# A change to a kernel

A Trainium2 kernel in raw Bass. Each change is traced through the code before it is run; then its result is given, and at the end why.

## The inputs

From the reference program:

~~~python
D_MODEL = 1024
BATCH = 1
SEQ = 512
DEPTH = 2
DEC_BATCH = 1
DEC_SEQ = 32
PAST_LEN = 1024
CHUNK = 64
Q_BLOCK = 128
MLA_HEADS = 8
MLA_D_NOPE = 64
MLA_D_ROPE = 32
MLA_D_V = 64
MLA_Q_RANK = 256
MLA_KV_RANK = 256
MLA_SCALE = (MLA_D_NOPE + MLA_D_ROPE) ** -0.5
ROPE_THETA = 10000.0
MASK_VALUE = -1e30
HG_HEADS = 4
HG_DK = 128
HG_DV = 128
LB_TINY = 1e-30
CM_CHUNK = 128
CM_GROUPS = 4
CM_WIDTH = 512
CM_GROUP_DIM = CM_WIDTH // CM_GROUPS
D_FF = -(-8 * D_MODEL // (3 * 256)) * 256
ALPHA = (2 * DEPTH) ** 0.25
BETA = (8 * DEPTH) ** -0.25
EPS = 1e-5
SPLIT_SIZES = (MLA_Q_RANK, MLA_KV_RANK, MLA_D_ROPE,
               HG_HEADS * HG_DK, HG_HEADS * HG_DK, HG_HEADS * HG_DV, HG_HEADS * HG_DV,
               CM_WIDTH, CM_WIDTH, D_MODEL, D_MODEL, D_MODEL)
D_IN = sum(SPLIT_SIZES)
kernel_name = "hybrid_mla_hgrn2_chunkmlp_stream_step"
~~~

The reference program's inputs, by name, type and shape:

~~~text
x_prompt: float32 [1, 512, 1024]
x_sample: float32 [1, 32, 1024]
cache_mla_ckv: float32 [2, 1, 1024, 256]
cache_mla_krope: float32 [2, 1, 1024, 32]
state_hgrn: float32 [2, 1, 4, 128, 128]
emb_ln_g: float32 [1024]
emb_ln_b: float32 [1024]
w_in: float32 [2, 1024, 6688]
q_norm_g: float32 [2, 256]
w_uq: float32 [2, 256, 768]
w_uk: float32 [2, 256, 8, 64]
kv_norm_g: float32 [2, 256]
w_uv: float32 [2, 256, 8, 64]
hg_lb: float32 [2, 512]
hg_norm_g: float32 [2, 4, 128]
cm_ln_g: float32 [2, 512]
cm_ln_b: float32 [2, 512]
cm_ws: float32 [2, 4, 128, 128]
cm_bs: float32 [2, 4, 128]
w_pa: float32 [2, 512, 1024]
w_pb: float32 [2, 512, 1024]
w_pc: float32 [2, 512, 1024]
w_o: float32 [2, 1024, 1024]
ln1_g: float32 [2, 1024]
ln1_b: float32 [2, 1024]
w_up: float32 [2, 1024, 5632]
w_down: float32 [2, 2816, 1024]
ln2_g: float32 [2, 1024]
ln2_b: float32 [2, 1024]
~~~

## The kernel

This version passes the check below. Parts that the changes do not touch are left out, as marked.

~~~python
from contextlib import ExitStack
import itertools
import numpy as np
import concourse.bass as bass
from concourse import mybir
F32 = mybir.dt.float32
F32R = mybir.dt.float32r
BF16 = mybir.dt.bfloat16
U8 = mybir.dt.uint8
ALU = mybir.AluOpType
ACT = mybir.ActivationFunctionType
AX = mybir.AxisListType
P = 128
DEPTH, D = 2, 1024
NP, NS = 512, 32
T = NP + NS
HALF = T // 2
PAST = 1024
KD = D // P
QR, KVR, ROPE, NOPE, HEADS, DV = 256, 256, 32, 64, 8, 64
QD = NOPE + ROPE
# ... lines 22 to 28 left out
POOL_LO = (1, 3, 5)
LEVELS = [1, 2, 4, 8, 16, 32, 64]
C_CKV, C_KR, C_HQ = QR, QR + KVR, QR + KVR + ROPE
C_HF, C_HI, C_HG, C_CU, C_CV, C_GATE = (C_HQ + 512 * i for i in range(1, 7))
# ... lines 33 to 38 stand in the diff
    units = [(0, None, 0)]
    for r in range(4):
        units += [(None, 2 * r, 0), (None, 2 * r, 1), (None, 2 * r + 1, 0)]
        units += [(r + 1, None, 0)] if r < 3 else []
        units += [(None, 2 * r + 1, 1)]
    return units
MB_UNITS = merge_b_units()
def unit_mb(u):
# ... lines 47 to 54 stand in the diff
        pair, c, part = unit_mb(n)
        if pair is not None:
            slots += [("query", n, 0, 4), ("query", n, 1, 4), ("keys", n, 0, 2)]
        else:
# ... lines 59 to 62 left out
    def at_slot(r, i):
        return next(j for j, slot in enumerate(slots) if slot[:3] == ("part", U_MB + 1 + 5 * r, 0)) + i
# ... lines 65 to 70 left out
    for r in range(4):
        rows_at = {}
        for i in range(8):
# ... lines 74 to 77 left out
            other("ACT", ends[first] + DUE["exp"], "exp", e)
            other("DVE", ends[first] + DUE["norm"], "norm", e)
            rows_at[i] = later(first, ROWS_LATER)
            tensor(rows_at[i], "rows", e)
            other("DVE", ends[rows_at[i]] + DUE["rows_out"], "rows_out", e)
        for c in range(4):
            slot = later(rows_at[2 * c + 1], VALUES_LATER)
            tensor(slot, "values", 4 * r + c)
            other("ACT", ends[slot] + DUE["heads_out"], "heads_out", 4 * r + c)
        slot = at_slot(r, 2)
        tensor(slot, "latent_q", r)
        other("ACT", ends[slot] + DUE["ql_out"], "ql_out", r)
        slot = at_slot(r, -5) if r else 2
        tensor(slot, "w_uk", r)
        other("ACT", ends[slot] + DUE["ukT_out"], "ukT_out", r)
# ... lines 93 to 99 stand in the diff
        if kind == "query":
            other("ACT", end + DUE["q_out"], "q_out", pair, k)
            other("DVE", end + DUE["rope"], "rope", pair, k)
            other("DVE", end + DUE["turn"], "turn", pair, k)
        elif kind == "keys":
            other("ACT", end + DUE["k_out"], "k_out", n, pair)
            if pair == 0:
                other("ACT", end + DUE["yb"], "yb_hi")
                other("DVE", end + DUE["yb"], "yb_lo")
        elif k == (3 if part else 7):
            if part:
                other("DVE", end + DUE["merge"], "merge", n, c)
            else:
                other("ACT", end + DUE["tanh"], "tanh", n, c)
# ... lines 114 to 158 left out
    for j, (kind, n, k) in enumerate(slots):
# ... lines 160 to 198 left out
def program(nc, A, OUT, ctx):
    def sb(name, shape, dt=F32):
        return ctx.enter_context(nc.sbuf_tensor(name, shape, dt))
# ... lines 202 to 226 left out
    def at_off(name, off, shape, dt=F32):
# ... lines 228 to 240 left out
    ckvh, ckvl = at_off("ckvh", 26112, [P, 2, T], F32R), at_off("ckvl", 30464, [P, 2, T], F32R)
# ... lines 242 to 248 left out
    S = at_off("S", 101376, [P, 2, HH, P])
# ... lines 250 to 256 left out
    krT = at_off("krT", 114176, [P, T])
# ... lines 258 to 260 left out
    qp, kp = at_off("qp", 51712, [P, 2, T]), at_off("kp", 60416, [P, 2, T])
# ... lines 262 to 266 left out
    qlat, qrs = at_off("qlat", 116352, [P, 2, HEADS * NS]), at_off("qrs", 118400, [P, HEADS * NS])
# ... lines 268 to 276 left out
    ring = ctx.enter_context(nc.psum_tensor("ring", [P, 2048], F32))
    bank = [ring[:, 512 * i:512 * i + 512] for i in range(4)]
    PER = {
        "w_hi": UNITS, "w_lo": UNITS, "w_used": UNITS,
# ... lines 281 to 284 left out
    for n in range(UNITS + 2):
        two = U_MB <= n < U_MA and unit_mb(n)[0] is not None
        count[n % RAW] += 32 if two else 16
        LOAD_AT.append(count[n % RAW])
# ... lines 289 to 296 stand in the diff
        "res_a": 8, "res_b": 8, "res_s": 16,
        "xu_col_hi": 1, "xu_col_lo": 1, "xu_hi": KD, "xu_lo": KD, "ln_r": 1, "ln_m": 1,
        "x_prod": KD, "x_norm": KD, "x_res": KD,
        "vec_load": 16 * 7, "cm_load": 16 * 4, "lb_done": 2,
# ... lines 301 to 304 left out
        "s_load": 16, "s_out": 32, "h_sq": 5, "h_rstd": 5, "h_stat": 3, "h_og": 5, "h_y": 2, "yb_hi": 4, "yb_lo": 4,
        "lat_sq": 2, "lat_stat": 4, "lat_rstd": 2, "lat_done": 2, "kr_done": 1,
        "lat_hi": 2, "lat_lo": 2, "ktm_out": 16 * 4,
        "q_tile": 8, "q_nope": 8, "q_rope": 8, "q_turned": 8, "uv_copy": 2, "uk_copy": 4, "ql_rope": 8,
        "a_max": 32, "a_bias": 32, "a_inv": 32, "a_prob": 32,
        "c_load": 32, "c_new": 3, "s_fill": 3, "s_fill2": 1, "s_max": 2, "s_bias": 2, "s_exp": 2, "s_inv": 2, "s_prob": 2,
# ... lines 311 to 326 left out
    def inc(name, times=1):
        if first_layer[0]:
            used[name] = used.get(name, 0) + times
        return S_(name), (16 if name in DMA_SEMS else 1)
    def at(name, layer, k):
        assert k + BEFORE.get(name, 0) > 0 or isinstance(layer, int) and layer > 0, name
        return S_(name), layer * PER[name] + (k + BEFORE.get(name, 0))
    def x_split(layer, k):
        which, k = k // KD, k % KD
        mine = [j for j in range(KD) if (j in POOL_LO) == (k in POOL_LO)]
        return at("x_lo_pool" if k in POOL_LO else "x_lo_dve", layer, len(mine) * which + mine.index(k) + 1)
# ... lines 338 to 344 stand in the diff
    BEFORE.update({"x_hi": KD, "x_lo_pool": len(POOL_LO), "x_lo_dve": KD - len(POOL_LO)})
    PRIMED = {"vector": ("tile_free0", "tile_free1", "w_lo", "cv_var", "cv_norm", "h_lo"), "tensor": ("w_used",)}
    for names in PRIMED.values():
# ... lines 348 to 351 left out
    def tile_view(t):
        return acc[t % 2][:, :].rearrange("p (b c) -> p b c", b=2)[:, :, 0:HALF]
    def flat_view(t):
        return acc[t % 2][:, 0:T].rearrange("p (b c) -> p b c", b=2)
    def wide_group(name):
        b = group_at[name] % 4
        return ring[:, 512 * b:512 * b + T].rearrange("p (b c) -> p b c", b=2)
    def mean_view(which):
        if which:
            return tile_view(tile_at["mean1"])
        b = group_at["mean00"] % 4
        return ring[:, 512 * b:512 * b + 1024].rearrange("p (b c) -> p b c", b=2)[:, :, 0:HALF]
    def up_view(t):
        return acc[t % 2][:, 2:1022].rearrange("p (b c) -> p b c", b=2)[:, :, 0:HALF]
# ... lines 366 to 369 left out
    def two(ap):
        return ap.rearrange("p (b c) -> p b c", b=2)
    def tile_freed(name, layer, i=0, per=0):
        t = tile_at[name]
        return at(f"tile_free{t % 2}", layer, t // 2 + 1 + (per // 2) * i)
    def tile_free(name, times=1):
        return inc(f"tile_free{tile_at[name] % 2}", times)
    def group_ready(name, layer):
        return at("group_ready", layer, group_at[name] + 1)
    def group_freed(name, layer):
        g = group_at[name]
        return at(f"group_free{g % 4}", layer, g // 4 + 1)
    def group_free(name):
        return inc(f"group_free{group_at[name] % 4}")
# ... lines 384 to 411 left out
    def passed(eng, name):
        eng.sem_inc(S_(f"{name}_passed"), 1)
# ... lines 414 to 429 left out
        def load(l, n, dst, src, i=0, per=0, first=True):
# ... lines 431 to 500 left out
    def _(pe):
        ngroup = [0]
        ntile = [0]
        def group(name, layer, pro=False):
            g = ngroup[0]
            ngroup[0] += 1
            group_at[name] = g
            if not (pro and g < 4):
                if pro:
                    pe.wait_ge(S_(f"group_free{g % 4}"), g // 4)
                else:
                    pe.wait_ge(*at(f"group_free{g % 4}", layer, g // 4))
            return bank[g % 4]
        def tile(name, layer, i=0, per=0):
            t = ntile[0]
            ntile[0] += 1
            tile_at[name] = t
            pe.wait_ge(*at(f"tile_free{t % 2}", layer, t // 2 + (per // 2) * i))
            return acc[t % 2]
        def unit_ready(layer, n, i=0, per=0):
# ... lines 521 to 528 left out
        def wide(dst, n, ks, hi, lo, k0=0, start=True, stop=True, kw=P, off=0, col=0, ready=None):
            w1, w2 = whi[n % 2], wlo[n % 2]
            last = None
            for a in range(ks):
                if ready:
                    pe.wait_ge(*ready(a))
                c = off + a * kw + col
                for q, (w, x) in enumerate(((w1, hi), (w1, lo), (w2, hi))):
                    for b in range(2):
                        last = pe.matmul(dst[:, b * 512:b * 512 + HALF], w[:, c:c + P],
                                         x[:, k0 + a, b * HALF:(b + 1) * HALF],
                                         start=start and a == 0 and q == 0, stop=stop and a == ks - 1 and q == 2)
            return last
        def token_major(layer, first, name):
            dsts = None
            for n in range(4):
# ... lines 545 to 559 left out
                last.then_inc(*inc("w_used"))
        def proj(layer, n, name):
            unit_ready(layer, n)
            dst = tile(name, layer)
            wide(dst, n, KD, xh, xl).then_inc(*inc("w_used"))
# ... lines 565 to 589 left out
        def mix(layer, c):
            g = group(f"mix{c}", layer)
            pe.wait_ge(*at("cv_done", layer, c + 1))
            if c == 0:
                for k in range(4):
                    pe.wait_ge(*group_freed(f"ws{k}", layer))
# ... lines 596 to 603 left out
        def tree_level(layer, v):
            if v == 0:
                pe.wait_ge(*tile_freed("hq3", layer))
# ... lines 607 to 639 left out
        def chunk_out(layer, c):
            g = group(f"o{c}", layer)
            w, q0 = (P, c * P) if c < 4 else (NS, NP)
            if c == 0:
                for k in range(4):
                    pe.wait_ge(*group_freed(f"tree7_{k}", layer))
            if c == 4:
                pe.wait_ge(*at("s_load", layer, 16))
            elif c > 0:
                pe.wait_ge(*group_freed(f"st{c - 1}", layer))
# ... lines 650 to 657 left out
        def chunk_state(layer, c):
            g = group(f"st{c}", layer)
            pe.wait_ge(*group_freed(f"kt{c}", layer))
# ... lines 661 to 698 left out
        def latents_to_rows(layer):
# ... lines 700 to 706 left out
            pe.wait_ge(*at("kr_done", layer, 1))
            g = group("krtm", layer)
            passed(pe, "pe")
            for c in range(5):
                t0 = c * P if c < 4 else T - P
                last = pe.transpose(g[:, c * P:(c + 1) * P - (P - ROPE)] if c < 4 else g[:, ROPE:2 * ROPE],
                                    krT[64:96, t0:t0 + P], ident[64:96, 64:96])
            last.then_inc(*inc("group_ready"))
        def head_queries(layer, n, r, j):
            if j == 0:
                unit_ready(layer, n)
                if r == 0:
                    pe.wait_ge(*at("lat_lo", layer, 2))
# ... lines 720 to 727 stand in the diff
            for k in range(2):
                last = pe.transpose(g[:, k * P:(k + 1) * P], ukf[:, k, :], ident)
            last.then_inc(*inc("group_ready"))
        def latent_q(layer, r):
            g = group(f"ql{r}", layer)
            pe.wait_ge(*group_freed(f"ukT{r}", layer))
            pe.wait_ge(*at("q_nope", layer, 2 * r + 2))
            for k in range(2):
                for j in range(2):
                    c = (2 * k + j) * NS
                    last = pe.matmul(g[:, c:c + NS], ukT[0:NOPE, j, k * P:(k + 1) * P], qp[0:NOPE, j, NP:T], start=True, stop=True)
            last.then_inc(*inc("group_ready"))
        def scores(layer, e):
            h, c = head_chunk(e)
# ... lines 742 to 751 stand in the diff
            g = group(f"t{e}", layer)
            pe.wait_ge(*at("a_prob", layer, e + 1))
            nk = (head_chunk(e)[1] + 1) * P
# ... lines 755 to 757 left out
        def attend(layer, p):
            r, c = divmod(p, 4)
            g = group(f"a{p}", layer)
            for j in range(2):
                pe.wait_ge(*group_freed(f"t{2 * p + j}", layer))
# ... lines 763 to 782 left out
        def sample_scores(layer, e):
            if e == 0:
                pe.wait_ge(*group_freed("ql3", layer))
                pe.wait_ge(*at("ql_rope", layer, 8))
                pe.wait_ge(*group_freed("crT1", layer))
                pe.wait_ge(*at("c_new", layer, 3))
            for c in range(3):
# ... lines 790 to 794 left out
                pe.matmul(g[:, 0:n], qrs[:, e * P:(e + 1) * P], krTs[:, ks], start=False, stop=True).then_inc(*inc("group_ready"))
# ... lines 796 to 803 left out
        def sample_values(layer, e):
            g = group(f"sol{e}", layer)
            for c in range(3):
                pe.wait_ge(*group_freed(f"st{e}_{c}T", layer))
# ... lines 808 to 812 left out
        def sample_heads(layer, e):
            g = group(f"sa{e}", layer)
            pe.wait_ge(*group_freed(f"sol{e}", layer))
# ... lines 816 to 821 left out
        def early_mean(layer, which, name):
            pe.wait_ge(*tile_freed(name, layer))
            for b in range(2):
                g = group(f"early{which}{b}", layer)
                pe.matmul(g[:, 0:HALF], ones_v, y[:, 0, b * HALF:(b + 1) * HALF], start=True, stop=True).then_inc(*inc("group_ready"))
# ... lines 827 to 844 left out
        def first_norm_mean(layer, b):
            g = group(f"mean0{b}", layer)
            pe.matmul(g[:, 0:HALF], ones_d, ysum[:, b * HALF:(b + 1) * HALF], start=True, stop=True).then_inc(*inc("group_ready"))
# ... lines 848 to 936 left out
        for name in PRIMED["tensor"]:
            pe.sem_inc(S_(name), 1)
        for l in layers():
# ... lines 940 to 957 left out
            for c in range(8):
# ... lines 959 to 965 left out
                wide(dst, n, 4, ych, ycl).then_inc(*inc("w_used"))
# ... lines 967 to 973 left out
            def with_steps(n, count, k0, dst, start, stop, steps):
                for k in range(count):
                    last = wide(dst, n, 1, xh, xl, k0=k0 + k, off=k * P, start=start and k == 0, stop=stop and k == count - 1)
                    if k == count - 1:
                        last.then_inc(*inc("w_used"))
# ... lines 979 to 1003 left out
            for n in range(2):
# ... lines 1005 to 1014 left out
                last.then_inc(*inc("w_used"))
            pe.wait_ge(*used_unit(l, U_UV + 1))
            pe.sem_inc(*inc("group_ready"))
# ... lines 1018 to 1021 left out
            for step, *arg in merge_b_order("PE"):
# ... lines 1023 to 1027 left out
                elif step == "part":
# ... lines 1029 to 1037 left out
                    if k == count - 1:
                        last.then_inc(*inc("w_used"))
# ... lines 1040 to 1049 left out
            for step, *arg in merge_a_order("PE"):
                if step == "part":
# ... lines 1052 to 1060 left out
                    if k == count - 1:
                        last.then_inc(*inc("w_used"))
# ... lines 1063 to 1117 left out
            with pe.Fori(1, KF // 2) as i:
                for j in range(4):
# ... lines 1120 to 1123 left out
                    last.then_inc(*inc("w_used", KF // 2 - 1))
            ntile[0] = t0 + 2 * KF
            for c in range(8):
                for j, (k0, kn) in enumerate(DOWN):
# ... lines 1128 to 1131 left out
                    if c == 0:
                        pe.wait_ge(*at("h_lo", l, k0 + kn))
                    wide(dst, n, kn, hh, hl, k0=k0, start=j == 0, stop=j == 2).then_inc(*inc("w_used"))
# ... lines 1135 to 1145 left out
    def _(act):
        def copy(dst, src):
            return act.activation(dst, src, ACT.Copy)
        def loaded(l, n, i=0, per=0):
            act.wait_ge(S_(f"load{n % RAW}"), l * PER[f"load{n % RAW}"] + (LOAD_AT[n] + 4 * per * i))
        def slot_free(l, n, i=0, per=0):
            act.wait_ge(*at("w_used", l, max(n - 1, 0) + per * i))
# ... lines 1153 to 1177 left out
        def next_hi(l, n):
            if n in (U_KR, U_KR + 1):
                hi_rope_key(l, n)
            elif U_MC <= n < U_CKV:
                hi_part(l, n, width=SLOT if (n - U_MC) % 2 == 0 else 4 * P)
            elif n in (U_UV, U_UV + 1):
                loaded(l, n)
                copy(uvr[:, n - U_UV, :], raw[n % RAW][:, 0:512]).then_inc(*inc("uv_copy"))
                hi_part(l, n, width=512)
            elif U_MB <= n < U_MA:
                pair, c, part = unit_mb(n)
                if pair is not None:
                    hi_pair(l, n, pair)
                else:
                    hi_part(l, n, width=SLOT if part == 0 else 4 * P)
            elif U_MA <= n < U_WO:
                hi_part(l, n, width=4 * P if unit_ma(n)[1] else SLOT)
            elif U_DN <= n < UNITS:
                hi_part(l, n, width=DOWN[(n - U_DN) % 3][1] * P)
            else:
                hi_part(l, n)
        def gate(l, name, n, k):
            act.wait_ge(*used_unit(l, n))
            if k >= 2:
                act.wait_ge(*tile_freed(f"p{name}{k - 2}", l))
            act.activation(two(gs[:, k % 2, :]), tile_view(tile_at[f"g{name}{k}"]), ACT.Sigmoid).then_inc(*tile_free(f"g{name}{k}"))
        def early_mean(l, which):
            for b in range(2):
                act.wait_ge(*group_ready(f"early{which}{b}", l))
                copy((gs[:, 0, :] if which else tmp[:, :])[:, b * HALF:(b + 1) * HALF], gbank(f"early{which}{b}")[:, 0:HALF]).then_inc(*group_free(f"early{which}{b}"))
# ... lines 1208 to 1221 left out
        def last_square(l, name):
            act.activation(small[:, 80:81], eps, ACT.Sqrt)
            act.wait_ge(*tile_freed(name, l))
# ... lines 1225 to 1228 left out
        def first_norm(l):
# ... lines 1230 to 1234 left out
            copy(two(rs[:, :]), wide_group("rstd0")).then_inc(*inc("ln_r"))
            act.wait_ge(*at("ln_r", l, 1))
            act.sem_inc(*group_free("rstd0"))
            act.sem_inc(*group_free("rest0"))
# ... lines 1239 to 1242 left out
        def rows_out(i):
# ... lines 1244 to 1257 left out
        def second_norm(l):
# ... lines 1259 to 1262 left out
            copy(two(tmp[:, :]), mean_view(1)).then_inc(*tile_free("mean1"))
# ... lines 1264 to 1301 left out
        for l in layers():
            for n in range(1, 4):
                next_hi(l, n + 1)
            for c in range(5):
# ... lines 1306 to 1308 left out
                else:
                    act.wait_ge(*used_unit(l, 3))
                    act.activation(vcm[:, c, :], acc[tile_at["cv4"] % 2][:, 0:512], ACT.Gelu).then_inc(*tile_free("cv4"))
            for k in range(4):
                next_hi(l, U_CU + k + 1)
                act.wait_ge(*used_unit(l, U_CU + k))
                act.activation(two(u[:, k, :]), tile_view(tile_at[f"cu{k}"]), ACT.Gelu).then_inc(*tile_free(f"cu{k}"))
# ... lines 1316 to 1320 left out
            for c in range(5):
# ... lines 1322 to 1324 left out
                else:
                    act.wait_ge(*used_unit(l, U_HI + 3))
                    copy(vhi[:, c, :], acc[tile_at["hi4"] % 2][:, 0:512]).then_inc(*tile_free("hi4"))
            for k in range(4):
# ... lines 1329 to 1331 left out
                act.activation(two(F[:, k, :]), tv, ACT.Sigmoid).then_inc(*inc("f_sig"))
                act.activation(two(K[:, k, :]), tv, ACT.Sigmoid, scale=-1.0).then_inc(*tile_free(f"hf{k}"))
            for k in range(4):
                next_hi(l, U_HQ + k + 1)
                act.wait_ge(*used_unit(l, U_HQ + k))
                copy(two(Q[:, k, :]), tile_view(tile_at[f"hq{k}"])).then_inc(*tile_free(f"hq{k}"))
            for k in range(4):
                next_hi(l, U_HG + k + 1)
                act.wait_ge(*used_unit(l, U_HG + k))
                act.activation(two(og[:, k, :]), tile_view(tile_at[f"hg{k}"]), ACT.Sigmoid).then_inc(*inc("og_sig"))
# ... lines 1342 to 1359 left out
            def latent_out(n, t, name, k):
                act.wait_ge(*used_unit(l, n))
                copy(two(t[:, k, :]), tile_view(tile_at[f"{name}{k}"])).then_inc(*tile_free(f"{name}{k}"))
            def latent_squares(which, t, name):
                for k in range(2):
                    act.wait_ge(*tile_freed(f"{name}{k}", l))
# ... lines 1366 to 1368 left out
            def latent_std(which):
                act.wait_ge(*at("lat_stat", l, 2 * which + 1))
                act.activation(small[:, L_STD + 5 * which:L_STD + 5 * which + 5], acc[tile_at[f"latn{which}"] % 2][:, 0:5],
                               ACT.Sqrt, bias=eps).then_inc(*tile_free(f"latn{which}"))
            def hgrn_squares(c):
                w, q0 = (P, c * P) if c < 4 else (NS, NP)
                act.wait_ge(*group_freed(f"o{c}", l))
# ... lines 1376 to 1408 left out
            copy(ckvh[:, :, :], ckvn[:, :, :]).then_inc(*inc("lat_hi"))
# ... lines 1410 to 1415 left out
            next_hi(l, U_UV + 1)
# ... lines 1417 to 1419 left out
            next_hi(l, U_MB)
# ... lines 1421 to 1424 left out
            act.wait_ge(*at("h_og", l, 5))
            act.wait_ge(*at("s_out", l, 32))
            for c in range(5):
# ... lines 1428 to 1433 stand in the diff
            copy(krtm[:, 4, :], gb_[:, 0, ROPE:2 * ROPE]).then_inc(*group_free("krtm"))
            def exps(e):
                nk = (head_chunk(e)[1] + 1) * P
# ... lines 1437 to 1441 left out
            def heads_out(p):
# ... lines 1443 to 1445 left out
            for step, *arg in merge_b_order("ACT"):
                if step == "hi":
                    next_hi(l, arg[0])
                elif step == "q_out":
# ... lines 1450 to 1452 left out
                        act.wait_ge(*group_ready(f"ql{pair - 1}", l))
                        act.wait_ge(*group_ready(f"s{8 * pair - 1}", l))
                    copy(two(qp[0:NOPE, j, :]), tile_view(tile_at[f"q{2 * pair + j}"])[0:NOPE]).then_inc(*inc("q_nope"))
# ... lines 1456 to 1464 stand in the diff
                        copy(ybh[:, h, :], o[:, h, :]).then_inc(*inc("yb_hi"))
                elif step == "tanh":
                    n, c = arg
                    act.wait_ge(*used_unit(l, n))
                    if c >= 2:
                        act.wait_ge(*tile_freed(f"pb{c - 2}", l))
                    act.activation(two(gs[:, c % 2, :]), tile_view(tile_at[f"gb{c}"]), ACT.Tanh, scale=0.5).then_inc(*tile_free(f"gb{c}"))
                elif step == "ukT_out":
                    pair, = arg
                    act.wait_ge(*group_ready(f"ukT{pair}", l))
                    for j in range(2):
                        ins = copy(ukT[0:NOPE, j, :], gbank(f"ukT{pair}")[64 * j:64 * j + 64, 0:KVR])
                    ins.then_inc(*group_free(f"ukT{pair}"))
                elif step == "ql_out":
# ... lines 1479 to 1495 left out
            def rope_keys():
                for h in range(2):
                    act.wait_ge(*group_ready(f"crT{h}", l))
                    act.wait_ge(*at("s_fill", l, 3))
# ... lines 1500 to 1525 left out
            for step, *arg in merge_a_order("ACT"):
                if step == "hi":
                    next_hi(l, arg[0])
                elif step == "tanh":
                    n, c = arg
                    act.wait_ge(*used_unit(l, n))
                    if c == 0:
                        act.wait_ge(*tile_freed("pb7", l))
                    act.activation(two(ga[:, c, :]), tile_view(tile_at[f"ga{c}"]), ACT.Tanh, scale=0.5).then_inc(*tile_free(f"ga{c}"))
                elif step == "keys_out":
                    cached_keys(*arg)
                elif step == "new_keys":
                    for k in range(2):
                        copy(ckvT[:, k, PAST:PAST + NS], ckvn[:, k, NP:T]).then_inc(*inc("c_new"))
                    act.wait_ge(*at("s_fill", l, 3))
                    copy(krTs[64:96, PAST:PAST + NS], krT[64:96, NP:T]).then_inc(*inc("c_new"))
# ... lines 1542 to 1553 left out
                elif step == "ya_hi":
                    if arg[0] == 0:
                        act.wait_ge(*group_freed("a15", l))
                        copy(yah[:, :, 0:NP], att[:, :, 0:NP]).then_inc(*inc("ya_hi"))
                    else:
                        act.wait_ge(*group_freed("sa1", l))
# ... lines 1560 to 1619 left out
    def _(dve):
# ... lines 1621 to 1629 left out
        def next_lo(l, n):
            if n in (U_KR, U_KR + 1):
                dve.wait_ge(*at("w_hi", l, n + 1))
                r = raw3(n, 4, ROPE)
                w, h = (t[n % 2][:, 0:512].rearrange("p (k c) -> p k c", c=P) for t in (wlo, whi))
                tt(w[:, :, 64:96], r, f32(h[:, :, 64:96]), ALU.subtract)
                negated_lo(w[:, :, 96:112], r[:, :, 16:32], f32(h[:, :, 96:112]))
                tt(w[:, :, 112:128], r[:, :, 0:16], f32(h[:, :, 112:128]), ALU.subtract).then_inc(*inc("w_lo"))
            elif U_MC <= n < U_CKV:
                lo_part(l, n, width=SLOT if (n - U_MC) % 2 == 0 else 4 * P)
            elif n in (U_UV, U_UV + 1):
                lo_part(l, n, width=512)
            elif U_MB <= n < U_MA:
                pair, c, part = unit_mb(n)
                if pair is None:
                    lo_part(l, n, width=SLOT if part == 0 else 4 * P)
                else:
                    dve.wait_ge(*at("w_hi", l, n + 1))
                    r = raw[n % RAW][:, 0:4 * QD].rearrange("p (k c) -> p k c", c=QD)
                    w, h = (t[n % 2][:, 0:4 * P].rearrange("p (k c) -> p k c", c=P) for t in (wlo, whi))
                    tt(w[:, :, 0:QD], r, f32(h[:, :, 0:QD]), ALU.subtract)
                    negated_lo(w[:, :, QD:QD + 16], r[:, :, NOPE + 16:QD], f32(h[:, :, QD:QD + 16]))
                    tt(w[:, :, QD + 16:P], r[:, :, NOPE:NOPE + 16], f32(h[:, :, QD + 16:P]), ALU.subtract)
                    tt(wlo[n % 2][:, 4 * P:6 * P], raw[n % RAW][:, 4 * QD:4 * QD + 2 * P], f32(whi[n % 2][:, 4 * P:6 * P]),
                       ALU.subtract).then_inc(*inc("w_lo"))
            elif U_MA <= n < U_WO:
                lo_part(l, n, width=4 * P if unit_ma(n)[1] else SLOT)
            elif U_DN <= n < UNITS:
                lo_part(l, n, width=DOWN[(n - U_DN) % 3][1] * P)
            else:
                lo_part(l, n)
# ... lines 1661 to 1676 left out
        def residual(l, which, k, name, used):
# ... lines 1678 to 1680 left out
            if k == 7:
                dve.wait_ge(*at("res_s", l, 8 * which + 7))
                tt(two(ysum[:, :]), two(ysum[:, :]), tile_view(tile_at[name]), ALU.add).then_inc(*inc("res_s"))
            tt(two(y[:, k, :]), two(y[:, k, :]), tile_view(tile_at[name]), ALU.add).then_inc(*tile_free(name))
            if 0 < k < 7:
                dve.wait_ge(*tile_freed(name, l))
# ... lines 1687 to 1693 left out
        def early_center(l, which, k):
            if k == 0:
                for b in range(2):
                    dve.wait_ge(*group_freed(f"early{which}{b}", l))
# ... lines 1698 to 1703 left out
        def norm_sums(l, which):
            dve.wait_ge(*group_ready(f"sums{which}", l))
            dve.tensor_copy(small[:, 81:86], gbank(f"sums{which}")[:, 0:5]).then_inc(*group_free(f"sums{which}"))
            dve.wait_ge(*group_freed(f"sums{which}", l))
            tt(small[:, 81:86], small[:, 81:86], small[:, 81:86], ALU.mult).then_inc(*inc("ln_square"))
        def norm_var(l, which):
# ... lines 1710 to 1712 left out
            dve.wait_ge(*group_freed(f"squares{which}", l))
            dve.sem_inc(*inc("ln_var"))
# ... lines 1715 to 1717 left out
        def first_norm(l):
# ... lines 1719 to 1725 left out
            dve.scalar_tensor_tensor(two(tmp[:, :]), mean_view(0), -1.0, two(rs[:, :]), ALU.mult, ALU.mult).then_inc(*inc("ln_m"))
            dve.wait_ge(*at("ln_m", l, 1))
            for name in ("mean00", "mean01"):
                dve.sem_inc(*group_free(name))
        def rows_out(i):
# ... lines 1731 to 1734 left out
        def last_norm(l):
            mean, mean_sq, stats = small[:, 81:86], small[:, 20:25], gbank("yStats")
            dve.wait_ge(*tile_freed("dn7", l))
# ... lines 1738 to 1760 left out
        def second_norm(l):
            def center(k):
                if k == 1:
                    dve.wait_ge(*tile_freed("mean1", l))
                tt(two(y[:, k, :]), two(y[:, k, :]), two(tmp[:, :]) if k else mean_view(1), ALU.subtract).then_inc(*inc("ln_exact"))
# ... lines 1766 to 1772 left out
            for k in range(KD):
# ... lines 1774 to 1778 left out
                if k == 7:
                    dve.wait_ge(*at("ln_scaled", l, KD))
                    dve.sem_inc(*tile_free("rstd1"))
# ... lines 1782 to 1791 left out
        for name in PRIMED["vector"]:
            dve.sem_inc(S_(name), 1)
# ... lines 1794 to 1812 left out
        for c in range(5):
# ... lines 1814 to 1816 left out
            if c == 1:
                dve.wait_ge(S_("pro_group"), 2)
                dve.tensor_copy(pcol[:, 0:16], bank[0][:, 0:16]).then_inc(S_("group_free0"), 1)
                dve.tensor_copy(lbcol[:, 0, :, :], bank[1][:, 16:24].rearrange("p (l h) -> p l h", l=DEPTH)).then_inc(S_("group_free1"), 1)
                dve.wait_ge(S_("group_free1"), 1)
# ... lines 1822 to 1826 left out
        dve.wait_ge(S_("group_free0"), 1)
# ... lines 1828 to 1850 left out
        for l in layers():
# ... lines 1852 to 1856 left out
            def cv_stats(c):
                if c < 4:
                    dve.wait_ge(*group_freed(f"cv{c}", l))
                else:
                    dve.wait_ge(*tile_freed("cv4", l))
# ... lines 1862 to 1874 left out
            def mixed(c):
# ... lines 1876 to 1883 left out
                dve.wait_ge(*group_freed(f"mix{c}", l))
# ... lines 1885 to 1893 left out
            def after_cu(k):
# ... lines 1895 to 1898 left out
                if k == 1:
# ... lines 1900 to 1903 left out
                    for g_ in range(4):
                        dve.wait_ge(*group_freed(f"ws{g_}", l))
# ... lines 1906 to 1917 left out
            def after_hf(k):
                dve.wait_ge(*at("f_sig", l, k + 1))
                dve.tensor_scalar(F[:, k, :], F[:, k, :], lbl[:, 0, k:k + 1], lbl[:, 1, k:k + 1], ALU.mult, ALU.add).then_inc(*inc("f_done"))
                dve.wait_ge(*tile_freed(f"hf{k}", l))
# ... lines 1922 to 1924 left out
            dve.wait_ge(*tile_freed("cu3", l))
            projections(U_HQ, 4, mixed)
            def after_hg(k):
# ... lines 1928 to 1930 left out
                dve.scalar_tensor_tensor(two(og[:, k, :]), two(og[:, k, :]), vcol[:, V_HGG + k:V_HGG + k + 1],
                                         tile_view(tile_at[f"hg{k}"]), ALU.mult, ALU.mult).then_inc(*tile_free(f"hg{k}"))
# ... lines 1933 to 1936 left out
            def level_select(v, c):
# ... lines 1938 to 1946 left out
                elif v > 5:
                    mm = LEVELS[v - 1]
                    g3 = gbank(name)[:, 0:HH * 64].rearrange("p (h n) -> p h n", h=HH)
                    dve.wait_ge(*group_freed(f"tree{v - 1}_{c}", l))
# ... lines 1951 to 1955 left out
                else:
# ... lines 1957 to 1961 left out
                    dve.wait_ge(*group_freed(f"tree{v - 1}_{c}", l))
# ... lines 1963 to 1984 left out
            for c in range(8):
# ... lines 1986 to 1990 left out
                dve.wait_ge(*tile_freed(f"gc{c}", l))
                dve.wait_ge(*used_unit(l, U_MC + 2 * c + 1))
                tt(two(m[:, c, :]), two(gs[:, c % 2, :]), tile_view(tile_at[f"pc{c}"]), ALU.mult).then_inc(*tile_free(f"pc{c}"))
            def state_after(c):
# ... lines 1995 to 1999 left out
                if c < 4:
                    dve.wait_ge(*group_freed(f"st{c - 1}", l))
# ... lines 2002 to 2008 left out
            def latent_recip(which):
                dve.wait_ge(*tile_freed(f"latn{which}", l))
                dve.reciprocal(small[:, L_RSTD + 5 * which:L_RSTD + 5 * which + 5],
                               small[:, L_STD + 5 * which:L_STD + 5 * which + 5]).then_inc(*inc("lat_rstd"))
            def latent(which, t, gcol):
# ... lines 2014 to 2017 left out
                ins.then_inc(*tile_free(f"latr{which}"))
                dve.wait_ge(*tile_freed(f"latr{which}", l))
                dve.sem_inc(*inc("lat_done"))
            def latent_lo(which, lo, t, hi):
                dve.wait_ge(*at("lat_hi", l, which + 1))
                tt(lo[:, :, :], t[:, :, :], f32(hi[:, :, :]), ALU.subtract).then_inc(*inc("lat_lo"))
            def rope_key():
                dve.wait_ge(*used_unit(l, U_KR + 1))
                kv_ = tile_view(tile_at["kr"])
                tt(two(krT[64:96, :]), kv_[64:96], two(rot[64:96, :]), ALU.mult)
                tt(two(tmp[64:96, :]), kv_[96:128], two(rot[96:128, :]), ALU.mult).then_inc(*tile_free("kr"))
                dve.wait_ge(*tile_freed("kr", l))
                tt(krT[64:96, :], krT[64:96, :], tmp[64:96, :], ALU.add).then_inc(*inc("kr_done"))
            def tokens_of(t, c):
                return t[:, :, c * P:(c + 1) * P] if c < 4 else t[:, :, NP:T]
            def hgrn_gate(c):
                dve.wait_ge(*at("h_sq", l, c + 1))
                tt(tokens_of(o, c), tokens_of(o, c), tokens_of(og, c), ALU.mult).then_inc(*inc("h_og"))
            def hgrn_recip(c):
                dve.wait_ge(*group_freed(f"hn{c}", l))
                dve.reciprocal(small[:, H_RSTD + HH * c:H_RSTD + HH * c + HH],
                               small[:, H_STD + HH * c:H_STD + HH * c + HH]).then_inc(*inc("h_rstd"))
            def hgrn_scale(i):
                dve.wait_ge(*at("h_stat", l, i + 1))
                for c in HR_CHUNKS[i]:
                    dve.wait_ge(*at("h_og", l, c + 1))
# ... lines 2044 to 2046 left out
                    ins.then_inc(*(tile_free(f"hr{i}") if c == HR_CHUNKS[i][-1] else inc("h_y")))
# ... lines 2048 to 2060 left out
            next_lo(l, U_KR + 1)
            state_after(3)
            hgrn_scale(0)
            latent_lo(0, ckvl, ckvn, ckvh)
            hgrn_gate(2)
            hgrn_recip(2)
            hgrn_gate(3)
            next_lo(l, U_UV)
            latent_recip(1)
            rope_key()
            state_after(4)
            next_lo(l, U_UV + 1)
            hgrn_recip(3)
            latent(1, cqn, V_QG)
# ... lines 2075 to 2082 stand in the diff
                dve.wait_ge(*group_ready(f"s{e}", l))
                if e >= 2:
                    dve.wait_ge(*at("a_bias", l, e - 1))
                dve.tensor_reduce(small[:, 50 + e % 2:51 + e % 2], gbank(f"s{e}")[:, 0:nk], AX.X, ALU.max).then_inc(*inc("a_max"))
                dve.wait_ge(*at("a_max", l, e + 1))
                if e >= 4:
                    dve.wait_ge(*group_freed(f"s{e - 4}", l))
                dve.tensor_scalar(small[:, 36 + e % 4:37 + e % 4], small[:, 50 + e % 2:51 + e % 2], -SCALE, None, ALU.mult).then_inc(*inc("a_bias"))
            def normalise(e):
                nk = (head_chunk(e)[1] + 1) * P
                dve.wait_ge(*group_freed(f"s{e}", l))
# ... lines 2094 to 2104 left out
            for step, *arg in merge_b_order("DVE"):
                if step == "lo":
                    next_lo(l, arg[0])
                elif step == "rope":
                    pair, j = arg
                    h = 2 * pair + j
                    qv = tile_view(tile_at[f"q{h}"])
# ... lines 2112 to 2115 left out
                    tt(two(qp[64:96, j, :]), qv[64:96], two(rot[64:96, :]), ALU.mult).then_inc(*inc("q_rope"))
                    if h > 0:
                        dve.wait_ge(*at("q_turned", l, h))
                    dve.wait_ge(*at("q_nope", l, h + 1))
                    tt(two(tmp[64:96, :]), qv[96:128], two(rot[96:128, :]), ALU.mult).then_inc(*tile_free(f"q{h}"))
                elif step == "turn":
                    pair, j = arg
# ... lines 2123 to 2133 stand in the diff
                    for h in range(HH):
                        dve.wait_ge(*at("yb_hi", l, h + 1))
                        tt(ybl[:, h, :], o[:, h, :], f32(ybh[:, h, :]), ALU.subtract).then_inc(*inc("yb_lo"))
                elif step == "merge":
                    n, c = arg
                    dve.wait_ge(*tile_freed(f"gb{c}", l))
                    dve.wait_ge(*used_unit(l, n))
                    dve.scalar_tensor_tensor(two(gs[:, c % 2, :]), two(gs[:, c % 2, :]), 1.0, tile_view(tile_at[f"pb{c}"]),
                                             ALU.add, ALU.mult).then_inc(*inc("mrg_t"))
                    dve.wait_ge(*at("mrg_t", l, c + 1))
                    dve.scalar_tensor_tensor(m[:, c, :], gs[:, c % 2, :], 0.5, m[:, c, :], ALU.mult, ALU.add).then_inc(*tile_free(f"pb{c}"))
                elif step == "max":
                    maxima(*arg)
                elif step == "norm":
# ... lines 2148 to 2151 left out
            dve.memset(krTs[:, :], 0.0).then_inc(*inc("s_fill"))
            dve.wait_ge(*at("ktm_out", l, 64))
            dve.memset(ps[:, PAST:PAST + 96], MASKED).then_inc(*inc("s_fill"))
            def sample_max(e):
                for c in range(3):
                    dve.wait_ge(*group_freed(f"ss{e}{c}", l))
                dve.wait_ge(*(at("s_fill", l, 3) if e == 0 else at("s_fill2", l, 1)))
# ... lines 2159 to 2169 left out
            for step, *arg in merge_a_order("DVE"):
# ... lines 2171 to 2183 left out
                elif step == "merge":
                    n, k = arg
                    dve.wait_ge(*tile_freed(f"ga{k}", l))
                    dve.wait_ge(*used_unit(l, n))
                    dve.scalar_tensor_tensor(two(ga[:, k, :]), two(ga[:, k, :]), 1.0, tile_view(tile_at[f"pa{k}"]),
                                             ALU.add, ALU.mult).then_inc(*tile_free(f"pa{k}"))
                    dve.wait_ge(*tile_freed(f"pa{k}", l))
# ... lines 2191 to 2209 left out
            def up_normalised(j, f, i, times):
                t, col = tile_at[f"up{j}"], UP_COL + 2 * (j % 2)
                dst = gs[:, j % 2, :]
                dve.wait_ge(*at("w_used", l, U_UP + j + 1 + 4 * i))
# ... lines 2214 to 2216 left out
                tt(two(dst), up_view(t), two(rs[:, :]), ALU.mult).then_inc(*tile_free(f"up{j}", times))
                dve.wait_ge(*tile_freed(f"up{j}", l, i, 4))
# ... lines 2219 to 2265 left out
    def _(pool):
# ... lines 2267 to 2284 left out
        for l in layers():
# ... lines 2286 to 2297 left out
            pool.wait_ge(*group_freed("st3", l))
# ... lines 2299 to 2303 left out
            pool.wait_ge(*group_freed("st4", l))
            passed(pool, "pool")
            pool.dma_start(OUT["st_s"][l, 0].rearrange("h k v -> k h v"), S[:, 0, :, :]).then_inc(S_("s_out"), 16)
            pool.wait_ge(*at("h_og", l, 5))
            pool.wait_ge(*group_ready("hn4", l))
            passed(pool, "pool")
            for j in range(2):
                pool.dma_start(qp[96:100, j, :], A["mask_rows"][0]).then_inc(S_("mask_rows"), 16)
                pool.dma_start(kp[96:100, j, :], A["mask_rows"][1]).then_inc(S_("mask_rows"), 16)
# ... lines 2313 to 2317 left out
            pool.wait_ge(*group_freed("krtm", l))
# ... lines 2319 to 2365 left out
~~~

## The check

Each version is built for the chip and then run in the instruction-level simulator with its race detector on. The run must end, and the outputs must be finite and agree with the reference within bounds. A version can fail by a data race, a semaphore race, a deadlock, NaN or inf, wrong values, a read of memory that it has not written, or a refusal by the build. The simulator fills memory that was never written with NaN and refuses most reads of bytes that still belong to an earlier tile.

## Change 1, to the kernel above

~~~diff
--- before.py
+++ after.py
@@ -33,6 +33,7 @@
 RAW = 4
 SLOT = 8 * P
 U_CV, U_CU, U_HI, U_HF, U_HQ, U_HG, U_MC, U_CKV, U_CQ, U_KR = 0, 4, 8, 12, 16, 20, 24, 40, 42, 44
+RING_KEYS = (0, 1)
 U_UV, U_MB, U_MA, U_WO, U_UP, U_DN, UNITS = 46, 48, 68, 84, 92, 136, 160
 DOWN = [(0, 8), (8, 8), (16, 6)]
 def merge_b_units():
@@ -47,8 +48,8 @@
     return MB_UNITS[u - U_MB]
 SCORES_AT = [(0, 1, 3, 5, 8, 11, 14, 17)] * 3 + [(0, 1, 3, 5, 7, 9, 11, 13)]
 ROWS_LATER, VALUES_LATER = 8, 3
-DUE = {"max": 1.2, "exp": 2.3, "norm": 3.6, "rows_out": 0.6, "heads_out": 1.4, "tanh": 0.3, "merge": 0.5, "q_out": 0.2, "k_out": 0.2,
-       "rope": 0.2, "turn": 2.2, "ukT_out": 0.6, "ql_out": 0.8, "lo": 1.5, "lo_pair": 2.0, "yb": 1.5}
+DUE = {"max": 1.2, "exp": 2.3, "norm": 3.6, "rows_out": 0.6, "heads_out": 1.4, "tanh": 0.3, "merge": 0.5, "q_out": 0.2, "k_out": -0.1,
+       "rope": 0.2, "turn": 2.2, "ukT_out": 0.6, "ql_out": 0.8, "lo": 1.5, "lo_pair": 2.0, "yb": 3}
 def merge_b_order(engine):
     slots = []
     for n in range(U_MB, U_MA):
@@ -93,7 +94,7 @@
     for j, (kind, n, k, parts) in enumerate(slots):
         start, end = ends[j] - parts, ends[j]
         pair, c, part = unit_mb(n)
-        if k == 0 and kind != "keys":
+        if k == 0 and kind != "keys" and n > U_MB:
             paired = n + 1 < U_MA and unit_mb(n + 1)[0] is not None
             other("ACT", start, "hi", n + 1)
             other("DVE", start + DUE["lo_pair" if paired else "lo"], "lo", n + 1)
@@ -289,8 +290,8 @@
     for s in range(RAW):
         PER[f"load{s}"] = count[s] - (16 if s < 2 else 0)
     PER.update({
-        "tile_free0": 0, "tile_free1": 0, "group_ready": 212,
-        "group_free0": 53, "group_free1": 53, "group_free2": 53, "group_free3": 53,
+        "tile_free0": 0, "tile_free1": 0, "group_ready": 216,
+        "group_free0": 54, "group_free1": 54, "group_free2": 54, "group_free3": 54,
         "x_hi": KD, "x_lo_pool": len(POOL_LO), "x_lo_dve": KD - len(POOL_LO), "ln_biased": KD,
         "ln_ahead": 2, "ln_stat": 2, "ln_centered": 14, "ln_exact": 8, "ln_square": 2, "ln_var": 2, "ln_std": 2, "ln_sq": 16, "sq_sum": 12,
         "ln_rstd": 2, "ln_scaled": 8,
@@ -338,7 +339,7 @@
     DMA_SEMS = {"mask_rows", "load0", "load1", "load2", "load3", "vec_load", "cm_load", "s_load", "s_out", "ktm_out",
                 "c_load", "v_out", "xin_load", "y_out", "const_load", "xv_load"}
     tile_at, group_at = {}, {}
-    TILES = 152
+    TILES = 150
     PER["tile_free0"], PER["tile_free1"] = (TILES + 1) // 2, TILES // 2
     GROUPS = PER["group_ready"]
     PRO_GROUPS = 12
@@ -720,8 +721,18 @@
             dst = tile(f"q{2 * r + j}", layer)
             wide(dst, n, 2, cqh, cql, kw=2 * P, col=j * P).then_inc(*inc("q_tile"))
         def head_keys(layer, n, r):
-            dst = tile(f"k{r}", layer)
-            wide(dst, n, 2, ckvh, ckvl, off=4 * P).then_inc(*inc("w_used"))
+            if r in RING_KEYS:
+                group(f"k{r}", layer)
+                group(f"k{r}_half", layer)
+                b = group_at[f"k{r}"] % 4
+                assert b < 3
+                dst = ring[:, 512 * b:512 * b + 1024]
+            else:
+                dst = tile(f"k{r}", layer)
+            last = wide(dst, n, 1, ckvh, ckvl, off=4 * P, stop=False)
+            if r in RING_KEYS:
+                last.then_inc(inc("group_ready", 2)[0], 2)
+            wide(dst, n, 1, ckvh, ckvl, k0=1, off=5 * P, start=False).then_inc(*inc("w_used"))
         def w_uk_turned(layer, r):
             g = group(f"ukT{r}", layer)
             pe.wait_ge(*at("uk_copy", layer, r + 1))
@@ -742,10 +753,11 @@
             j, nk = h % 2, (c + 1) * P
             g = group(f"s{e}", layer)
             if e % 8 == 0:
-                pe.wait_ge(*tile_freed(f"k{h // 2}", layer))
-                pe.wait_ge(*at("ql_rope", layer, h + 2))
+                pe.wait_ge(*(group_freed(f"k{h // 2}_half", layer) if h // 2 in RING_KEYS else tile_freed(f"k{h // 2}", layer)))
                 if e == 0:
                     pe.wait_ge(*at("mask_rows", layer, 64))
+            if e % 8 < 2:
+                pe.wait_ge(*at("ql_rope", layer, h + 1))
             pe.matmul(g[:, 0:nk], qp[0:QD + 4, j, c * P:(c + 1) * P], kp[0:QD + 4, j, 0:nk], start=True,
                       stop=True).then_inc(*inc("group_ready"))
         def probs_to_rows(layer, e):
@@ -1428,6 +1440,8 @@
                 act.wait_ge(*group_ready(f"ktm{c}", l))
                 dst = ktm[:, c, :] if c < 4 else ctm[:, 8, :]
                 copy(dst, gbank(f"ktm{c}")[:, 0:KVR]).then_inc(*group_free(f"ktm{c}"))
+                if c == 1:
+                    next_hi(l, U_MB + 1)
             act.wait_ge(*group_ready("krtm", l))
             gb_ = gbank("krtm")[:, :].rearrange("p (c s) -> p c s", c=4)
             copy(krtm[:, 0:4, :], gb_[:, :, 0:ROPE])
@@ -1456,9 +1470,15 @@
                 elif step == "k_out":
                     n, pair = arg
                     act.wait_ge(*used_unit(l, n))
-                    kv_ = tile_view(tile_at[f"k{pair}"])
+                    kv_ = wide_group(f"k{pair}") if pair in RING_KEYS else tile_view(tile_at[f"k{pair}"])
                     copy(two(kp[0:NOPE, 0, :]), kv_[0:NOPE])
-                    copy(two(kp[0:NOPE, 1, :]), kv_[NOPE:P]).then_inc(*tile_free(f"k{pair}"))
+                    last = copy(two(kp[0:NOPE, 1, :]), kv_[NOPE:P])
+                    if pair in RING_KEYS:
+                        last.then_inc(*group_free(f"k{pair}"))
+                        act.wait_ge(*group_freed(f"k{pair}", l))
+                        act.sem_inc(*group_free(f"k{pair}_half"))
+                    else:
+                        last.then_inc(*tile_free(f"k{pair}"))
                 elif step == "yb_hi":
                     act.wait_ge(*tile_freed("hr2", l))
                     for h in range(HH):
@@ -2075,8 +2095,13 @@
             latent_lo(1, cql, cqn, cqh)
             next_lo(l, U_MB)
             hgrn_gate(4)
+            dve.wait_ge(*at("kr_done", l, 1))
+            for j in range(2):
+                dve.tensor_copy(kp[64:96, j, :], krT[64:96, :])
+            dve.memset(qrs[:, :], 0.0).then_inc(*inc("s_fill"))
+            hgrn_recip(4)
             hgrn_scale(1)
-            hgrn_recip(4)
+            next_lo(l, U_MB + 1)
             hgrn_scale(2)
             def maxima(e):
                 nk = (head_chunk(e)[1] + 1) * P
@@ -2123,11 +2148,8 @@
                     h = 2 * pair + j
                     dve.wait_ge(*tile_freed(f"q{h}", l))
                     tt(qp[64:96, j, :], qp[64:96, j, :], tmp[64:96, :], ALU.add).then_inc(*inc("q_turned"))
-                    if pair == 0:
-                        dve.tensor_copy(kp[64:96, j, :], krT[64:96, :])
-                        if j == 0:
-                            dve.memset(qrs[:, :], 0.0).then_inc(*inc("s_fill"))
-                            dve.wait_ge(*at("s_fill", l, 1))
+                    if h == 0:
+                        dve.wait_ge(*at("s_fill", l, 1))
                     dve.wait_ge(*at("q_turned", l, h + 1))
                     dve.tensor_copy(qrs[64:96, h * NS:(h + 1) * NS], qp[64:96, j, NP:T]).then_inc(*inc("ql_rope"))
                 elif step == "yb_lo":
~~~

### Trace

1. The hunks, in order.
 - `RING_KEYS = (0, 1)`: new constant naming key pairs.
 - `DUE`: `k_out` 0.2 to -0.1, `yb` 1.5 to 3. This moves list positions on ACT and DVE.
 - `merge_b_order`: `n > U_MB` drops the "hi"/"lo" steps issued from unit 48 for unit 49.
 - `PER`: `group_ready` 212 to 216, each `group_free` 53 to 54.
 - `TILES` 152 to 150.
 - `head_keys`: pairs 0 and 1 write PSUM `ring` (two banks) instead of `acc`; `group_ready` rises by 2 midway.
 - `scores`: waits on `k…_half` or the tile, and `ql_rope` at `h + 1` for `e % 8 < 2`.
 - ACT: `next_hi(l, U_MB + 1)` after `ktm1`.
 - `k_out`: reads `wide_group` for pairs 0 and 1, frees two groups.
 - DVE prelude: `kp[64:96]` copies and the `qrs` memset move here; `hgrn_recip(4)` comes before `hgrn_scale(1)`; `next_lo(l, U_MB + 1)` is added.
 - "turn": the copies and the memset are removed, `s_fill` wait kept for `h == 0`.

2. Counts. Each ring pair makes two groups, `k{r}` and `k{r}_half`, so 4 more: 212 + 4 = 216, and 216 / 4 = 54 per bank. Two tiles leave `acc`: 152 - 2 = 150, giving 75 and 75 through `(TILES + 1) // 2, TILES // 2`. The parity of tiles after k1 is unchanged; between k0 and k1 it flips, but users look up `tile_at`. All agree.

3. `group_ready`. `last.then_inc(inc("group_ready", 2)[0], 2)` adds 2 on the first half's last matmul, and `used` counts 2. Could a reader be released too early by it? `k_out` does not wait on it; it waits on `used_unit(l, n)`, which the second half's `.then_inc(*inc("w_used"))` supplies. Later groups wait for larger counts. The Trainium skill's TensorE page says matmuls start and complete in program order, so the counts stay in order. Closed.

4. Where the keys land in PSUM. `dst = ring[:, 512 * b:512 * b + 1024]` with `assert b < 3`. `wide` writes `dst[:, b * 512:b * 512 + HALF]`, with HALF = 544 / 2 = 272. Relative to the first bank:
 - token half 0 goes to columns 0..271;
 - token half 1 goes to columns 512..783.
 Each output stays in one bank. The accumulation has `start` only at a = 0, q = 0 of the first call; the second call has `start=False` and carries on with `k0=1, off=5 * P`. Weight column: the old call with ks = 2 used 4*P + a*P, so a = 1 gave 5*P. It matches, and `stop` is true only in the second call. The two halves lie in different banks, so neither `start` clears the other's bits. Whether b < 3 holds for both pairs depends on the group order, whose lines are partly left out; it stays open.

5. Who reads it. ACT: `kv_ = wide_group(f"k{pair}") if pair in RING_KEYS else tile_view(...)`. Do the two views have the same layout?
 - `tile_view`: `acc[t % 2][:, :].rearrange("p (b c) -> p b c", b=2)[:, :, 0:HALF]`, that is columns 0..271 and 512..783 of a 1024 column tile. This fits `wide`.
 - `wide_group`: `ring[:, 512 * b:512 * b + T].rearrange("p (b c) -> p b c", b=2)`. T = 544, so the slice is columns 0..543 and c = 272: half 0 is 0..271, half 1 is 272..543.
 Half 1 is therefore read from 272..543, while it was written at 512..783. The existing use is `rstd0`, freed together with `rest0`; its producer is left out, but the view itself is contiguous. `mean_view(0)` has the spaced form, with `+ 1024` and `[:, :, 0:HALF]`. The function is not altered by the diff.

6. The copy worked through. `copy(two(kp[0:NOPE, 0, :]), kv_[0:NOPE])` sends:
 - kp columns 0..271: the right keys for tokens 0..271;
 - kp columns 272..511: ring columns 272..511, which no matmul of this group writes, so they hold an earlier group's data;
 - kp columns 512..543: ring columns 512..543, which are the keys of tokens 272..303.
 The second copy, `kp[0:NOPE, 1, :]` from partitions 64..127, does the same. The PSUM page says that `first_mm` clears bits, not data, so the stale bytes remain readable. Are they finite? Every bank has had many earlier groups, and `s{e}`-like and `ktm` outputs of 256 columns or more vary in width. The prologue and `o` groups are likely to fill whole banks, but their lines are left out. Finite stale numbers are the likely case.

7. Who uses the bad columns. `scores` reads `kp[0:QD + 4, j, 0:nk]` with nk = (c + 1) * 128. At c = 0 and c = 1 nk is 128 and 256: right columns only. At c = 2 nk = 384, taking in 272..383; at c = 3 nk = 512, taking in 272..511. The mask does not hide all of them: a query 400 may attend to key 300. So heads 0 to 3 get wrong scores for the later queries, and softmax turns stale scores into finite wrong probabilities. This happens on every schedule and in both layers.

8. Freeing. `k{r}` is freed by the second copy, then ACT waits on it and increments `k{r}_half`. `scores` at e = 0 waits for `k0_half`, hence for both copies by issue order and the wait. Both banks stay held until then, and the reads stay in held banks. No race here.

9. `ql_rope` at `h + 1` for the first two scores of a pair. Head 2r needs count 2r + 1 and head 2r + 1 needs 2r + 2; each `turn` increments once. The `kp[64:96]` copies now come well before the first `ql_rope`, and `q_turned` precedes it. This closes provided `head_chunk` alternates heads, which is left out.

10. The moved `kp[64:96]` copies. They wait for `kr_done`, which covers the source. What else lives at byte 60416? Pool waits for `h_og` 5 and `group_ready("hn4")` before it writes kp and qp rows, so some HGRN buffer is shared. DVE has issued its fifth gate, but `hgrn_recip(4)`, with the `hn4` wait, now follows the copies. If the squares read for hn4 lie under kp, this is a data race. The lines that name the buffer at that offset are left out, so it remains possible only.

11. `qrs` memset. It increments `s_fill` once, followed by the `krTs` and `ps` fills, total 3 as before; `h == 0` still waits for 1. `qrs` itself is next written under that wait. Closed.

12. `next_hi(l, U_MB + 1)` at ktm1. `slot_free` needs `w_used` for units up to 47, and PE does the two U_UV units before its `used_unit(l, U_UV + 1)` wait. Nothing printed makes those units wait for `ktm2`. `next_lo` for 49 follows `w_hi`. No cycle appears.

13. Weighing. The certain fault is the layout mismatch of steps 5 to 7, which gives finite wrong keys. Behind it are a possible race on `kp` rows (step 10), a possible failing `assert b < 3` (step 4) and a small chance that the stale columns are reported as unwritten or NaN. The forecast is a completed run with wrong attention outputs for the prefill queries.

Verdict before the run: it gives wrong values (chance of passing: 4 in 100).

### Result

The version failed with a data race.

~~~text
RaceCondition: Single-core race (core 0)
WRITE(kp_94) without proper synchronization with prior op READ(og_69) which is DVE instruction #282, but this WRITE is only synchronized with DVE instructions through #276.
Prior Instruction I-16791 : DVE TensorTensor wait:S[h_sq]>=5 out=[dt.float32@o_73_set+512:[[2176, 128], [544, 4], [1, 32]]] in=[dt.float32@o_73_set+512:[[2176, 128], [544, 4], [1, 32]], dt.float32@og_69_set+512:[[2176, 128], [544, 4], [1, 32]]] op=AluOpType.mult  update:S[h_og]++1
Current Instruction I-16794 : DVE TensorCopy out=[dt.float32@kp_94_set+70176:[[1088, 32], [1, 544]]] in=[dt.float32@krT_89_set+34816:[[544, 32], [1, 544]]] 
~~~

## Trying a fix

Step 10 suspected the right copies but the wrong reader. The prior operation, #282, is `hgrn_gate(4)`: it waits for `h_sq` 5, reads `og` from column 512 and raises `h_og`. The current one is the `kp[64:96, j, :]` copy with j = 1, since 70176 = 64 * 1088 + 544. The moved copies wait only for `kr_done`, and the DVE is ordered through #276, so nothing makes the gate finish before its bytes are overwritten. A wait for `h_og` 5 supplies that. Pool takes it together with `group_ready("hn4")` before its `qp` and `kp` rows; both waits go before the copies, which stay early. Separately, steps 5 to 7 hold: `wide_group` reads the second half from 272, while `wide` writes it from 512. A view spaced by 512 mends that.

~~~diff
--- before.py
+++ after.py
@@ -1471,5 +1471,9 @@
                     n, pair = arg
                     act.wait_ge(*used_unit(l, n))
-                    kv_ = wide_group(f"k{pair}") if pair in RING_KEYS else tile_view(tile_at[f"k{pair}"])
+                    if pair in RING_KEYS:
+                        b = group_at[f"k{pair}"] % 4
+                        kv_ = ring[:, 512 * b:512 * b + 1024].rearrange("p (b c) -> p b c", b=2)[:, :, 0:HALF]
+                    else:
+                        kv_ = tile_view(tile_at[f"k{pair}"])
                     copy(two(kp[0:NOPE, 0, :]), kv_[0:NOPE])
                     last = copy(two(kp[0:NOPE, 1, :]), kv_[NOPE:P])
@@ -2097,4 +2101,6 @@
             hgrn_gate(4)
             dve.wait_ge(*at("kr_done", l, 1))
+            dve.wait_ge(*at("h_og", l, 5))
+            dve.wait_ge(*group_ready("hn4", l))
             for j in range(2):
                 dve.tensor_copy(kp[64:96, j, :], krT[64:96, :])
~~~

The `h_og` wait orders every gate before the `kp` copies. The `hn4` wait comes just before `hgrn_recip(4)`, which needs the same group freed anyway, so a new cycle is unlikely, and no count changes. The spaced view reads exactly columns 0..271 and 512..783 that the keys fill. What remains is a hidden race on the early `qrs` memset, or on the early weights of unit 49, whose neighbours in memory are left out. Chance of passing: 66 in 100.

The patched version passed the check.

The run confirms the two edits together; no run separates them, and the patched version was not run on a chip. The `h_og` wait cures the reported pair. `group_ready("hn4")` is more order than the message asks for, and no run shows a need for it. Whether the copies or the `qrs` memset need it rests on left-out lines, which place the buffers that the `hn4` group reads. The early copies and the ring keys stay.

## Why change 1 failed

The rule comes from the message: a DVE write must be ordered by a wait or an explicit drain after an earlier DVE read of the same bytes, and DVE queue position does not count. The `kr_done` count comes from `rope_key()`, which DVE issues before the gate, so that wait says nothing of the gate's read.

Before the change the copies stood in "turn", behind `dve.wait_ge(*tile_freed(f"q{h}", l))`. That wait is on the increment of the last `rope` instruction, which DVE issues after the fifth gate, so it covered the gate's read as well. The copies also stood after the `hgrn_scale` calls, which wait for `h_og` of their chunks; the change moved the copies in front of `hgrn_scale(1)` and `hgrn_scale(2)`.

On a chip the outcome is unclear: the VectorE page describes a DRAIN between DVE ops, and its measured hazard is read-after-write, not a write after a read.

The trace in hindsight. Step 10 reached the place but went the wrong way. It looked at the `hn4` squares and left the race "possible only". The neighbour was printed: `hgrn_gate(4)` directly above the copies, reading `og`. Pool's `pool.wait_ge(*at("h_og", l, 5))` before its own DMA into `kp[96:100, j, :]` hinted that the gates' operands share those bytes; that `og` itself lies there was confirmed only by the message. Step 10 also said DVE "has issued its fifth gate", which is issue, not completion.

Steps 5 to 7 hold as a reading of the code. The patched version also replaces that view for the ring keys, so the wrong values they predict were never run. Step 13 ranked that fault first and forecast a completed run, although DVE meets the copies before `scores` can read the keys, since `scores` waits for `ql_rope`.

To carry over. When a write into an overlaid buffer is moved earlier on an engine, find the earlier readers and writers of those bytes; the waits that other engines take before writing there help to find them. For a compute write on DVE, ACT or Pool, require a wait or an explicit drain that orders each of them before the write, even on the same engine: for example a wait on its own increment, for a compute access on that of a later compute instruction of its engine, or on an increment that is itself ordered after one of these.
